# A change to a kernel

A Trainium2 kernel in raw Bass. Each change is traced through the code before it is run; then its result is given, and at the end why.

## The inputs

From the reference program:

~~~python
D_MODEL = 1024
BATCH = 1
SEQ = 256
DEPTH = 2
N_A_LAYERS = DEPTH // 2
RET_HEADS = D_MODEL // 256
RET_DK = 256
RET_DV = 512
RET_CHUNK = 128
ATT_HEADS = D_MODEL // 128
ATT_HD = 128
MOBA_BLOCK = 256
MOBA_TOPK = 3
MOBA_QCHUNK = 16
D_FF = 2816
N_EXPERTS = 8
MOE_TOP_K = 2
D_FF_EXPERT = 3584
ALPHA = (2 * DEPTH) ** 0.25
BETA = (8 * DEPTH) ** -0.25
LN_EPS = 1e-5
GN_EPS = 1e-6
NEG_INF = -1e30
kernel_name = 'hybrid_retnet_moba_yoco_moe'
_drawn_inputs = setup_inputs
def setup_inputs(seed: int = 0) -> dict:
    key = jax.random.key(seed)
    ks = jax.random.split(key, 16)
    D = D_MODEL
    n_a = N_A_LAYERS
    n_b = DEPTH - n_a
    n_dense = (DEPTH + 1) // 2
    n_moe = DEPTH // 2
    qk_w = RET_HEADS * RET_DK
    v_w = RET_HEADS * RET_DV
    def nrm(k, shape, scale):
        return jax.random.normal(k, shape, jnp.float32) * scale
    x = nrm(ks[0], (BATCH, SEQ, D), 1.0)
    ln_g = 1.0 + nrm(ks[1], (DEPTH, 2, D), 0.02)
    ln_b = nrm(ks[2], (DEPTH, 2, D), 0.02)
    col_scale = jnp.concatenate([jnp.ones((2 * qk_w,), jnp.float32),
                                 jnp.full((v_w,), BETA, jnp.float32),
                                 jnp.ones((v_w,), jnp.float32)])
    ret_w_in = nrm(ks[3], (n_a, D, 2 * qk_w + 2 * v_w), D ** -0.5) * col_scale
    ret_gn_g = 1.0 + nrm(ks[4], (n_a, v_w), 0.02)
    ret_gn_b = nrm(ks[5], (n_a, v_w), 0.02)
    ret_w_out = nrm(ks[6], (n_a, v_w, D), BETA * v_w ** -0.5)
    kv_scale = jnp.concatenate([jnp.ones((D,), jnp.float32), jnp.full((D,), BETA, jnp.float32)])
    kv_w = nrm(ks[7], (D, 2 * ATT_HEADS * ATT_HD), D ** -0.5) * kv_scale
    moba_w_q = nrm(ks[8], (n_b, D, ATT_HEADS * ATT_HD), D ** -0.5)
    moba_w_out = nrm(ks[9], (n_b, ATT_HEADS * ATT_HD, D), BETA * D ** -0.5)
    ffn_w_in = nrm(ks[10], (n_dense, D, 2 * D_FF), D ** -0.5)
    ffn_w_out = nrm(ks[11], (n_dense, D_FF, D), BETA * D_FF ** -0.5)
    moe_router = nrm(ks[12], (n_moe, D, N_EXPERTS), D ** -0.5)
    moe_w_in = nrm(ks[13], (n_moe, N_EXPERTS, D, 2 * D_FF_EXPERT), D ** -0.5)
    moe_w_out = nrm(ks[14], (n_moe, N_EXPERTS, D_FF_EXPERT, D), BETA * D_FF_EXPERT ** -0.5)
    return {'x': x, 'ln_g': ln_g, 'ln_b': ln_b,
            'ret_w_in': ret_w_in, 'ret_gn_g': ret_gn_g, 'ret_gn_b': ret_gn_b, 'ret_w_out': ret_w_out,
            'kv_w': kv_w, 'moba_w_q': moba_w_q, 'moba_w_out': moba_w_out,
            'ffn_w_in': ffn_w_in, 'ffn_w_out': ffn_w_out,
            'moe_router': moe_router, 'moe_w_in': moe_w_in, 'moe_w_out': moe_w_out}
def setup_inputs(seed=0):
    import zlib
    import numpy as np
    out = dict(_drawn_inputs(seed))
    spreads = {}
    factors = {'ret_gn_g': 7.605, 'ret_gn_b': 8.0}
    for name, (base, spread) in spreads.items():
        noise = np.random.default_rng([zlib.crc32(name.encode()), seed]).standard_normal(out[name].shape)
        drawn = base * np.exp(spread * noise) if base else spread * noise
        out[name] = __import__('jax').numpy.asarray(drawn.astype(out[name].dtype))
    for name, factor in factors.items():
        out[name] = (out[name] * factor).astype(out[name].dtype)
    return out
~~~

## The kernel

This version passes the check below. Parts that the changes do not touch are left out, as marked.

~~~python
import math
from contextlib import ExitStack
import concourse.bass as bass
import concourse.mybir as mybir
ALU = mybir.AluOpType
ACT = mybir.ActivationFunctionType
AX = mybir.AxisListType
F32 = mybir.dt.float32
F32R = mybir.dt.float32r
U32 = mybir.dt.uint32
I32 = mybir.dt.int32
P = 128
BANK = 512
RAW = 6
SPLIT = 3
# ... lines 16 to 23 left out
def build(nc, x, ln_g, ln_b, ret_w_in, ret_gn_g, ret_gn_b, ret_w_out, kv_w, moba_w_q, moba_w_out,
          ffn_w_in, ffn_w_out, moe_router, moe_w_in, moe_w_out, out):
    _, SEQ, D = x.shape
    T = SEQ // P
    KD = D // P
    DEPTH = ln_g.shape[0]
    ALPHA = (2 * DEPTH) ** 0.25
    RH = D // 256
    VW = ret_w_out.shape[1]
    DV = VW // RH
    RIN = ret_w_in.shape[2]
    AH = D // P
    FF = ffn_w_out.shape[1]
    FB = 256
    NFB = FF // FB
# ... lines 39 to 42 left out
    U_RET_IN = 0
    U_RET_OUT = U_RET_IN + RIN // BANK * 2
    U_FFN = U_RET_OUT + VW // P // 2
    U_KVQ = U_FFN + 3 * NFB
# ... lines 47 to 74 left out
        pair, b, j = phase // (2 * (LAST + 1)), phase // 2 % (LAST + 1), 2 * (phase // (2 * (LAST + 1))) + phase % 2
# ... lines 76 to 103 left out
    Y_AT = {END[j, "out", LAST]: j for j in range(JOBS - 1)}
    SCATTER_AT = {END[j, "out", LAST] + (4 + 4 * t if j < JOBS - 2 else 3 + 3 * t): (j, t) for j in range(JOBS - 1) for t in range(T)}
# ... lines 106 to 113 stand in the diff
    kv_in = kv_w.rearrange("(k p) n -> p k n", p=P)
    q_in = moba_w_q.rearrange("a (k p) n -> p (a k) n", p=P)
# ... lines 116 to 119 left out
    moe_out = moe_w_out.rearrange("a e (k p) n -> p (a e k) n", p=P)
    router_in = moe_router.rearrange("a (k p) n -> p (a k) n", p=P)
# ... lines 122 to 127 stand in the diff
    ctx = ExitStack()
    with ctx:
        def sem(name):
            return ctx.enter_context(nc.semaphore(name))
        map_at = [(nc.sbuf_base + 31) // 32 * 32]
        def place(name, shape, dt=F32, at=None):
            size = (math.prod(shape[1:]) * 4 + 31) // 32 * 32
            line = ALIGN if size >= ALIGN else 32
            start = (map_at[0] + line - 1) // line * line if at is None else at
            assert start + size <= nc.sbuf_usable_end, name
            if at is None:
                map_at[0] = start + size
            return nc.alloc_sbuf_tensor_at(name, shape, dt, offset=start), start
        raw, _ = place("raw", [P, RAW, UNIT])
# ... lines 142 to 149 stand in the diff
        row_sum, _ = place("row_sum", [P, T])
        neg_mean, _ = place("neg_mean", [P, T])
        square_sum, _ = place("square_sum", [P, T])
        std, _ = place("std", [P, T])
        spare, _ = place("spare", [P, 1])
        rstd, _ = place("rstd", [P, T])
        router, _ = place("router", [P, KD, EX])
        iota_expert, _ = place("iota_expert", [P, EX])
        area = map_at[0]
        qkT, _ = place("qkT", [P, 2 * KD, SEQ])
        zT_hi, zT_at = place("zT_hi", [P, VW // P, SEQ], F32R)
        vals, vals_at = place("vals", [P, RH, T, DV])
        zT_lo, _ = place("zT_lo", [P, VW // P, SEQ], F32R, at=vals_at)
        gated, _ = place("gated", [P, RH, T, DV])
        decay, _ = place("decay", [P, RH, SEQ])
        attT, _ = place("attT", [P, 2, 3 * P])
        gn, _ = place("gn", [P, 2, 2, DV])
        normed, _ = place("normed", [P, T, DV])
        gstats, _ = place("gstats", [P, T, 6])
        gmv, _ = place("gmv", [P, T, 2])
        gstd, _ = place("gstd", [P, T])
        grstd, _ = place("grstd", [P, T])
        map_at[0] = area
        ln_gb, ln_gb_at = place("ln_gb", [P, 2, D])
        ones, _ = place("ones", [P, P])
        before, _ = place("before", [P, P])
        iota_slot, _ = place("iota_slot", [P, P])
        iota_twice, _ = place("iota_twice", [P, 2, HALF])
        merge, _ = place("merge", [P, HALF])
        key_low, _ = place("key_low", [P, EX])
        capacity, _ = place("capacity", [P, EX])
        key_limit, _ = place("key_limit", [P, EX])
# ... lines 182 to 184 left out
        centred, _ = place("centred", [P, T, D], at=shared)
        act2, _ = place("act2", [P, 2 * FB])
        hid2, _ = place("hid2", [P, 2 * FB])
        fT_hi, _ = place("fT_hi", [P, 2, 2, SEQ], F32R)
        fT_lo, _ = place("fT_lo", [P, 2, 2, SEQ], F32R)
        att_v, _ = place("att_v", [P, D // BANK, T, BANK])
        kqT, _ = place("kqT", [P, 2 * KD, SEQ])
        prob, _ = place("prob", [P, T, AH, SEQ])
        pT, _ = place("pT", [P, 2, 3 * P])
        neg_max, _ = place("neg_max", [P, T, AH])
        psum_p, _ = place("psum_p", [P, T, AH])
        inv_p, _ = place("inv_p", [P, T, AH])
        map_at[0] = shared
        h_hi, _ = place("h_hi", [P, T, D], F32R)
        h_lo, _ = place("h_lo", [P, T, D], F32R)
# ... lines 200 to 202 left out
        ln_last, _ = place("ln_last", [P, 2, D], at=xT_at)
        whi_more, _ = place("whi_more", [P, UNIT], F32R, at=ln_gb_at)
        xg_again, _ = place("xg_again", [P, KD, 2, P], F32R, at=ln_gb_at)
        wlo_more, _ = place("wlo_more", [P, UNIT], F32R)
        xg_small = [place(f"xg_small{i}", [P, KD, P], F32R)[0] for i in range(2)]
        act4, act4_at = place("act4", [P, W])
        rows4, _ = place("rows4", [P, W], at=act4_at)
        act_small, _ = place("act_small", [P, BANK], at=past_at)
        gT_hi, gT_at = place("gT_hi", [P, 8, P], F32R)
        gT_last, _ = place("gT_last", [P, 8, P], F32R, at=gT_at)
        gT_lo, gT_lo_at = place("gT_lo", [P, 8, P], F32R)
        gT_small, gT_small_at = place("gT_small", [P, 8, P], F32R)
        y_hi_last, _ = place("y_hi_last", [P, D], F32R, at=gT_lo_at)
        y_lo_last, _ = place("y_lo_last", [P, D], F32R, at=gT_small_at)
        sel, _ = place("sel", [P, 2, T, 2 * P], F32R)
        selT = [place(f"selT{i}", [P, T * P], F32R)[0] for i in range(2)]
        logits, _ = place("logits", [P, T, EX])
        top, _ = place("top", [P, T, 8])
        top_i, _ = place("top_i", [P, T, 8], U32)
        top_f, _ = place("top_f", [P, 2, T])
        hot, _ = place("hot", [P, 2, T, EX])
        hot_w, _ = place("hot_w", [P, 2, T, EX])
        member, _ = place("member", [P, T, EX])
        two, _ = place("two", [P, 4, T])
        slot_expert, _ = place("slot_expert", [P, T, EX])
        gate_expert, _ = place("gate_expert", [P, T, EX])
        slot_of, _ = place("slot_of", [P, T, 2 * EX])
        gate_of, _ = place("gate_of", [P, T, 1 + EX])
        key, _ = place("key", [P, EX])
        key_sorted, _ = place("key_sorted", [P, EX])
        expert_at, _ = place("expert_at", [P, EX], U32)
        expert_f, _ = place("expert_f", [P, EX])
        is_at, _ = place("is_at", [P, EX, EX])
        by_position, _ = place("by_position", [P, T, EX, EX])
        excess, _ = place("excess", [P, EX])
        most, _ = place("most", [P, 1])
        over, _ = place("over", [P, 1], I32)
        more_raw, _ = place("more_raw", [P, MRAW - RAW, UNIT])
        ps = ctx.enter_context(nc.psum_tensor("ps", [P, 8, BANK], F32))
# ... lines 242 to 249 left out
        gn_landed = [sem(f"gn_landed{i}") for i in range(RH)]
# ... lines 251 to 256 left out
        decay_exp = sem("decay_exp")
        decay_ready = sem("decay_ready")
# ... lines 259 to 264 stand in the diff
        ret_y = sem("ret_y")
        gn_var = sem("gn_var")
# ... lines 267 to 279 left out
        f_silu = sem("f_silu")
        f_mul = sem("f_mul")
        fT_done = sem("fT_done")
        fT_hi_done = sem("fT_hi_done")
        fT_lo_done = sem("fT_lo_done")
# ... lines 285 to 289 left out
        scores_read = sem("scores_read")
# ... lines 291 to 339 left out
            return u + RAW * r
        def unit_done(eng, u, r):
# ... lines 342 to 349 stand in the diff
            if u >= RAW or not isinstance(r, int):
                sp.wait_ge(lo_done, number(u - back + 1, r))
            dst = raw[:, u % RAW, :].rearrange("p (k n) -> p k n", k=rows)
            sp.dma_start(dst, src).then_inc(landed[u % RAW], 16)
# ... lines 354 to 356 left out
        def write_hi(act, u, r, src):
            if u >= SPLIT:
                act.wait_ge(unit_used, number(u - SPLIT + 1, r))
            nc.scalar.activation(whi[:, u % SPLIT, :], src, ACT.Copy).then_inc(hi_done, 1)
        def split_lo(dve, u, r=0):
            write_lo(dve, u, r, raw[:, u % RAW, :])
        def write_lo(dve, u, r, src):
            dve.wait_ge(hi_done, number(u + 1, r))
            nc.vector.tensor_tensor(wlo[:, u % SPLIT, :], src,
                                    whi[:, u % SPLIT, :].bitcast(F32), ALU.subtract).then_inc(lo_done, 1)
# ... lines 367 to 409 left out
        block = ctx.enter_context(nc.Block())
# ... lines 411 to 485 left out
        def _(pool):
# ... lines 487 to 509 left out
            pool.wait_ge(decay_exp, RH)
            pool.affine_select(out=decay[:, :, :], in_=decay[:, :, :], compare_op=ALU.is_ge, fill=0.0, base=0,
                               pattern=[[0, RH], [1, SEQ]], channel_multiplier=-1).then_inc(decay_ready, 1)
            for head in range(RH):
                for t in range(T):
# ... lines 515 to 517 left out
                    pool.tensor_tensor(g, g, normed[:, t, :], ALU.mult).then_inc(z_ready, 1)
                if head + 2 < RH:
                    load_gn(head + 2)
            pool.wait_ge(score_done, RH)
# ... lines 522 to 532 left out
            for t in range(T):
                pool.affine_select(out=past[:, t, :], in_=past[:, t, :], compare_op=ALU.is_ge, fill=NEVER,
                                   base=t * P, pattern=[[-1, SEQ]], channel_multiplier=1).then_inc(tables, 1)
            pool.iota(iota_twice[:, :, :], pattern=[[0, 2], [1, HALF]], base=1, channel_multiplier=0,
                      allow_small_or_imprecise_dtypes=True).then_inc(moe_tables, 1)
            pool.tensor_tensor(merge[:, :], ident[:, 0:HALF], ident[:, HALF:P], ALU.add).then_inc(moe_tables, 1)
# ... lines 539 to 550 left out
            def select(q, t, small, position):
                if small:
                    dst, table = sel[:, q % 2, t, P:2 * P], iota_twice[:, :, :].rearrange("p a n -> p (a n)")
                else:
                    dst, table = sel[:, q % 2, t, 0:P], iota_slot[:, :]
# ... lines 556 to 566 left out
        @block.scalar
        def _(act):
            def drain_xT(n, t):
                for g in (2 * t, 2 * t + 1):
                    c = 4 * (g % 2)
                    act.wait_ge(filled, FILLED_XT[n] + g + 1)
                    nc.scalar.activation(xT_hi[:, c:c + 4, t * P:(t + 1) * P], bank(x_bank(n, t) + g % 2, 4),
                                         ACT.Copy).then_inc(act_drained, 1)
# ... lines 575 to 583 stand in the diff
                nc.scalar.activation(zT_hi[:, 4 * head:4 * head + 4, t * P:(t + 1) * P], bank(7, 4),
                                     ACT.Copy).then_inc(zT_hi_done, 1)
# ... lines 586 to 590 left out
            def norm_std(n, t):
                act.wait_ge(ln_square, T * n + t + 1)
                nc.scalar.activation(std[:, t:t + 1], square_sum[:, t:t + 1], ACT.Sqrt, scale=1.0 / D,
# ... lines 594 to 622 left out
            for head in range(RH):
                nc.scalar.activation(decay[:, head, :], decay[:, head, :], ACT.Exp,
                                     scale=math.log1p(-2.0 ** (-5 - head))).then_inc(decay_exp, 1)
            drain_xT(0, 0)
            drain_xT(0, 1)
            for i in range(PIECES):
                w = slice(i * UNIT // PIECES, (i + 1) * UNIT // PIECES)
                act.wait_ge(first_piece[i] if i < PIECES - 1 else landed[0], 16)
                nc.scalar.activation(whi[:, 0, w], raw[:, 0, w], ACT.Copy).then_inc(first_hi if i < PIECES - 1 else hi_done, 1)
            for u in range(1, AHEAD):
# ... lines 633 to 641 stand in the diff
            for s in range(12):
                u, c = U_RET_IN + QK_UNITS + 4 + s, 2 + s // 2
                if s % 2 == 1 and c < RH:
                    drain_block(u, 0, vals[:, c, 0, :], 2 + 2 * (c % 2))
                elif s % 2 == 1:
                    unit_done(act, u, 0)
                    nc.scalar.activation(gated[:, c - RH, :, :], ps[:, 2 + 2 * (c % 2):4 + 2 * (c % 2), :],
                                         ACT.Silu).then_inc(silu_g, 1)
# ... lines 650 to 652 left out
                if s >= 2 and s % 2 == 0 and (s - 2) // 2 < RH:
                    act.wait_ge(gn_var, T * ((s - 2) // 2 + 1))
                    nc.scalar.activation(gstd[:, :], gmv[:, :, 1], ACT.Sqrt, bias=eps[:, 1:2]).then_inc(gn_std, 1)
            for u in range(U_RET_OUT, U_FFN - AHEAD):
                if u < U_RET_OUT + T:
                    drain_zT_hi(T * (RH - 1) + u - U_RET_OUT)
                split_hi(act, u + AHEAD)
            norm_between(0, U_FFN)
            def drain_fT(b, buf=0):
                if b is None:
                    act.wait_ge(fT_done, 1)
                    nc.scalar.activation(fT_hi[:, buf], bank(2, 2), ACT.Copy).then_inc(fT_hi_done, 1)
                else:
                    act.wait_ge(f_mul, b + 1)
                    nc.scalar.activation(fT_hi[:, buf].rearrange("p c n -> p (c n)"), hid2[:, :],
                                         ACT.Copy).then_inc(fT_hi_done, 1)
            def ffn_pair(r, first=False, last=False):
                for half in range(2):
                    u, b = U_FFN + 2 + 3 * half, 2 * r + half + 1
# ... lines 672 to 683 stand in the diff
                                 ACT.Silu).then_inc(f_silu, 1)
            split_hi(act, U_FFN + 1 + AHEAD)
            ffn_pair(0, first=True)
# ... lines 687 to 689 left out
            norm_between(1, U_KVQ)
            def copy_pT(head):
                act.wait_ge(pT_done, head + 1)
                nc.scalar.activation(pT[:, 0, :], ps[:, 6, 0:3 * P], ACT.Copy).then_inc(pT_act, 1)
            for s in range(12):
                u, pair = U_KVQ + s, (s - 2) // 2
                if s == 11:
                    copy_pT(0)
# ... lines 698 to 705 stand in the diff
                    split_hi(act, u + AHEAD)
            for pair in range(AH // 2):
                if pair + 1 < AH // 2:
# ... lines 709 to 712 left out
                nc.scalar.activation(xT_hi[:, 2 * pair:2 * pair + 2, :], bank(pair % 2, 2),
                                     ACT.Copy).then_inc(oT_hi_done, 1)
                if pair == 2:
                    split_hi(act, U_ATT_OUT + AHEAD)
            def drain_router_xT(t):
                act.wait_ge(filled, FILLED_XT[3] + 2 * t + 1)
                nc.scalar.activation(xT[:, 0:4, t * P:(t + 1) * P], bank(6, 4), ACT.Copy).then_inc(act_drained, 1)
            def split_h(t):
                act.wait_ge(h_ready, T * 2 + t + 1)
                nc.scalar.activation(h_hi[:, t, :], h[:, t, :], ACT.Copy).then_inc(h_hi_done, 1)
# ... lines 723 to 735 left out
            def copy_first():
                for g in (0, 2):
                    act.wait_ge(gathered_first, g + 1)
                    nc.scalar.activation(xg_big[0][:, 2 * g:2 * g + 2, :, :].rearrange("p k s n -> p (k s n)"),
                                         ps[:, 4 + g, :], ACT.Copy).then_inc(first_act, 1)
            def moe_hi(n):
                if n < MOE_UNITS:
                    moe_landed(act, n)
                    if n != SPLIT:
                        act.wait_ge(unit_used, U_MOE + n - (MSPLIT if n > SPLIT else SPLIT) + 1)
                    nc.scalar.activation(moe_split(n)[0], moe_raw(n), ACT.Copy).then_inc(hi_done, 1)
            def again_hi(p, i):
                if i < JOB_UNITS:
                    again_landed(act, p, i)
                    act.wait_ge(unit_used, U_AGAIN + i - SPLIT + 1 + JOB_UNITS * p)
                    nc.scalar.activation(whi[:, i % SPLIT, :], raw[:, i % RAW, :], ACT.Copy).then_inc(hi_done, 1)
            def moe_unit_done(n):
                act.wait_ge(unit_used, U_MOE + n + 1)
            def silu_gate(half):
                nc.scalar.activation(act4[:, half * BANK:(half + 1) * BANK], ps[:, half, :], ACT.Silu).then_inc(big_silu, 1)
            def hidden_hi(half, at):
                nc.scalar.activation(gT_hi[:, 4 * half:4 * half + 4, :], bank(at, 4), ACT.Copy).then_inc(big_hi, 1)
            def copy_rows(n):
                if n in GATE_AT:
# ... lines 760 to 762 left out
                    for half in range(BLOCK_UNITS[b] // 2):
                        nc.scalar.activation(rows4[:, half * BANK:(half + 1) * BANK], ps[:, half, :],
                                             ACT.Copy).then_inc(gate_copied, 1)
                if n in UP_AT:
# ... lines 767 to 769 left out
                    for half in range(BLOCK_UNITS[b] // 2):
                        nc.scalar.activation(rows4[:, half * BANK:(half + 1) * BANK], ps[:, 2 + half, :],
                                             ACT.Copy).then_inc(up_copied, 1)
# ... lines 773 to 783 left out
            def small_drains(n):
                if n in GATE_TURN_AT:
# ... lines 786 to 790 left out
                    nc.scalar.activation(act_small[:, 0:w], ps[:, 0, 0:w], ACT.Silu).then_inc(small_silu, 1)
# ... lines 792 to 799 left out
            def copy_selT(j, at):
                act.wait_ge(selT_done, j + 1)
                nc.scalar.activation(selT[1 if at == 7 else j % 2][:, :], ps[:, at, 0:T * P], ACT.Copy).then_inc(selT_ready, 1)
            def copy_first_small():
                for g in range(2):
                    act.wait_ge(gathered, g + 1)
                    nc.scalar.activation(xg_small[0][:, 4 * g:4 * g + 4, :], bank(6 + g, 4),
                                         ACT.Copy).then_inc(small_copied, 1)
            def copy_gathered(pair, k):
                src = ps[:, 1, 0:2 * (P + HALF)].rearrange("p (s n) -> p s n", s=2)
                act.wait_ge(gathered, gathers(pair) + k + 1)
                nc.scalar.activation(xg_big[pair % 2][:, k, :, :], src[:, :, 0:P], ACT.Copy).then_inc(big_copied, 1)
                nc.scalar.activation(xg_small[pair % 2][:, k, :].rearrange("p (s n) -> p s n", s=2), src[:, :, P:P + HALF],
                                     ACT.Copy).then_inc(small_copied, 1)
            def drain_y(done, at, to):
                act.wait_ge(unit_used, done)
                for half in range(2):
                    nc.scalar.activation(to[:, half * BANK:(half + 1) * BANK], ps[:, at + half, :],
                                         ACT.Copy).then_inc(y_hi_done, 1)
# ... lines 819 to 821 left out
            for n in range(MOE_UNITS):
# ... lines 823 to 828 left out
                if n in (1, 5):
# ... lines 830 to 832 left out
                    nc.scalar.activation(h[:, n // 5, :], h[:, n // 5, :], ACT.Copy, scale=ALPHA).then_inc(h_scaled, 1)
# ... lines 834 to 845 left out
            with act.If(more > 0):
                with act.Fori(0, JOBS) as p:
                    for k in range(KD):
                        act.wait_ge(gathered, GATHERS + k + 1 + KD * p)
                        nc.scalar.activation(xg_again[:, k, :, :].rearrange("p s n -> p (s n)"), ps[:, 7, 0:2 * P],
                                             ACT.Copy).then_inc(big_copied, 1)
# ... lines 852 to 871 left out
        def _(dve):
# ... lines 873 to 877 left out
            def lo_of(dst, src, hi):
                return nc.vector.tensor_tensor(dst, src, hi.bitcast(F32), ALU.subtract)
            def drain_xT(n, t):
                for g in (2 * t, 2 * t + 1):
                    c = 4 * (g % 2)
                    dve.wait_ge(act_drained, DR_XT[n] + g + 1)
                    lo_of(xT_lo[:, c:c + 4, t * P:(t + 1) * P], bank(x_bank(n, t) + g % 2, 4),
                          xT_hi[:, c:c + 4, t * P:(t + 1) * P]).then_inc(dve_drained, 1)
# ... lines 886 to 894 stand in the diff
                        dve.wait_ge(tile0_summed, n + 1)
                    else:
                        unit_done(dve, LAST_SUM[n], 0)
                    then(nc.vector.scalar_tensor_tensor(out=h[:, t, :], in0=h[:, t, :], scalar=ALPHA,
                                                        in1=ps[:, 2 + 2 * t:4 + 2 * t, :].rearrange("p b n -> p (b n)"),
                                                        op0=ALU.mult, op1=ALU.add, accum_out=row_sum[:, t:t + 1]))
                nc.vector.tensor_scalar(neg_mean[:, t:t + 1], row_sum[:, t:t + 1], -1.0 / D, None,
                                        ALU.mult).then_inc(ln_mean, 1)
# ... lines 903 to 905 left out
                then(nc.vector.scalar_tensor_tensor(out=centred[:, t, :], in0=h[:, t, :], scalar=neg_mean[:, t:t + 1],
                                                    in1=(ln_last if n == 3 else ln_gb)[:, 0, :], op0=ALU.add, op1=ALU.mult))
            def norm_end(n, t):
# ... lines 909 to 911 left out
                for c in range(0, D, w):
                    nc.vector.scalar_tensor_tensor(out=h[:, t, c:c + w], in0=centred[:, t, c:c + w],
                                                   scalar=rstd[:, t:t + 1], in1=(ln_last if n == 3 else ln_gb)[:, 1, c:c + w],
                                                   op0=ALU.mult, op1=ALU.add).then_inc(h_ready, 1)
# ... lines 916 to 928 left out
            for i in range(PIECES):
# ... lines 930 to 934 left out
                lo_of(wlo[:, 0, w], raw[:, 0, w], whi[:, 0, w]).then_inc(first_lo if i < PIECES - 1 else lo_done, 1)
            for u in range(1, AHEAD):
# ... lines 937 to 945 stand in the diff
            def decayed(head):
                dve.wait_ge(score_done, head + 1)
# ... lines 948 to 951 left out
                for a, b, c in ((0, SEQ, 0), (SEQ, SEQ + P, 0)):
                    nc.vector.scalar_tensor_tensor(out=attT[:, head % 2, a:b], in0=ps[:, 6, a:b],
                                                   scalar=256.0 ** -0.5, in1=decay[:, head, c:c + b - a],
                                                   op0=ALU.mult, op1=ALU.mult).then_inc(att_ready, 1)
# ... lines 956 to 960 left out
            def group_norm(head):
# ... lines 962 to 964 left out
                for t in range(T):
                    if head >= 1:
                        dve.wait_ge(z_ready, T * (head - 1) + t + 1)
                    nc.vector.scalar_tensor_tensor(out=normed[:, t, :], in0=ps[:, t, :],
                                                   scalar=gmv[:, t, 0:1], in1=gn[:, head % 2, 0, :],
                                                   op0=ALU.subtract, op1=ALU.mult).then_inc(y_read, 1)
                    dve.wait_ge(y_read, T * head + t + 1)
                    nc.vector.scalar_tensor_tensor(out=normed[:, t, :], in0=normed[:, t, :],
                                                   scalar=grstd[:, t:t + 1], in1=gn[:, head % 2, 1, :],
                                                   op0=ALU.mult, op1=ALU.add).then_inc(norm_ready, 1)
# ... lines 975 to 995 left out
            for u in range(U_RET_OUT, U_FFN - AHEAD):
                if u < U_RET_OUT + T:
                    drain_zT_lo(T * (RH - 1) + u - U_RET_OUT)
                split_lo(dve, u + AHEAD)
            norm_between(0, U_FFN)
            def drain_fT(b, buf=0):
                if b is None:
                    dve.wait_ge(fT_hi_done, 1)
                    lo_of(fT_lo[:, buf], bank(2, 2), fT_hi[:, buf]).then_inc(fT_lo_done, 1)
                else:
                    dve.wait_ge(fT_hi_done, b + 1)
                    lo_of(fT_lo[:, buf].rearrange("p c n -> p (c n)"), hid2[:, :],
                          fT_hi[:, buf].rearrange("p c n -> p (c n)")).then_inc(fT_lo_done, 1)
            def ffn_pair(r, first=False, last=False):
                for half in range(2):
# ... lines 1011 to 1026 stand in the diff
                                    act2[:, :].rearrange("p (t n) -> p t n", t=T), ps[:, 0:2, FB:2 * FB],
                                    ALU.mult).then_inc(f_mul, 1)
            split_lo(dve, U_FFN + 1 + AHEAD)
            ffn_pair(0, first=True)
# ... lines 1031 to 1033 left out
            norm_between(1, U_KVQ)
            def scores(pair):
                dve.wait_ge(s_done, pair + 1)
                for t in range(T):
                    w = P * (t + 1)
                    for i in range(2):
# ... lines 1040 to 1046 stand in the diff
                for t in range(T):
                    ins = nc.vector.tensor_reduce(neg_max[:, t, 2 * pair:2 * pair + 2],
                                                  prob[:, t, 2 * pair:2 * pair + 2, 0:P * (t + 1)], AX.X, ALU.max,
                                                  negate=True)
                ins.then_inc(max_ready, 1)
            def probabilities(pair):
                dve.wait_ge(p_exp, 2 * T * (pair + 1))
                then(nc.vector.reciprocal(inv_p[:, :, 2 * pair:2 * pair + 2], psum_p[:, :, 2 * pair:2 * pair + 2]))
                for t in range(T):
                    for head in (2 * pair, 2 * pair + 1):
                        p = prob[:, t, head, 0:P * (t + 1)]
                        ins = nc.vector.tensor_scalar(p, p, inv_p[:, t, head:head + 1], None, ALU.mult)
# ... lines 1059 to 1063 left out
            for s in range(12):
                u, pair = U_KVQ + s, (s - 3) // 2
                if s == 11:
# ... lines 1067 to 1074 stand in the diff
                    scores((s - 4) // 2)
                elif s >= 5:
                    probabilities((s - 5) // 2)
            for pair in range(AH // 2):
# ... lines 1079 to 1083 left out
                lo_of(xT_lo[:, 2 * pair:2 * pair + 2, :], bank(pair % 2, 2),
                      xT_hi[:, 2 * pair:2 * pair + 2, :]).then_inc(oT_lo_done, 1)
            split_lo(dve, U_ATT_OUT + AHEAD)
            def drain_router_xT(t):
                dve.wait_ge(filled, FILLED_XT[3] + 2 * t + 2)
                nc.vector.tensor_copy(xT[:, 4:8, t * P:(t + 1) * P], bank(7, 4)).then_inc(dve_drained, 1)
# ... lines 1090 to 1103 left out
            def experts_of(t):
# ... lines 1105 to 1112 left out
                nc.vector.tensor_tensor(member[:, t, :], hot[:, 0, t, :], hot[:, 1, t, :], ALU.add).then_inc(member_ready, 1)
# ... lines 1114 to 1122 left out
            def again_lo(p, i):
                if i < JOB_UNITS:
                    dve.wait_ge(hi_done, U_AGAIN + i + 1 + JOB_UNITS * p)
                    lo_of(wlo[:, i % SPLIT, :], raw[:, i % RAW, :], whi[:, i % SPLIT, :]).then_inc(lo_done, 1)
# ... lines 1127 to 1279 left out
        def _(pe):
            def passes(dst, a_hi, a_lo, b_hi, b_lo, start, stop):
                pe.matmul(dst, a_hi, b_hi, start=start, stop=False, skip_group_check=True)
                pe.matmul(dst, a_hi, b_lo, start=False, stop=False, skip_group_check=True)
                return pe.matmul(dst, a_lo, b_hi, start=False, stop=stop, skip_group_check=True)
            def unit_ready(u, r=0):
                pe.wait_ge(lo_done, number(u + 1, r))
            def transposes_x(n, t):
# ... lines 1288 to 1292 left out
                if t == 1:
                    if n in (1, 2):
                        pe.wait_ge(dve_drained, DR_XT[n] + 2)
                    elif n == 3:
                        drained(DR_XT[n] + 1)
# ... lines 1298 to 1302 left out
            def xT_ready(n, t):
                pe.wait_ge(dve_drained, DR_XT[n] + 2 * t + 2)
# ... lines 1305 to 1319 left out
            def column_unit(u, r, at):
                if u > 0:
                    unit_ready(u, r)
                for c in range(2):
                    for k in range(KD):
                        if u == 0 and c == 0 and k % (KD // PIECES) == 0:
                            if k < KD - KD // PIECES:
                                pe.wait_ge(first_lo, k // (KD // PIECES) + 1)
# ... lines 1328 to 1335 stand in the diff
                pe.wait_ge(dve_drained, n)
            def out_product(u, r, a_hi, a_lo, first, last_k):
                unit_ready(u, r)
                for t in range(T):
                    last = out_product_tile(u, t, a_hi, a_lo, first, last_k)
                last.then_inc(unit_used, 1)
            def out_product_tile(u, t, a_hi, a_lo, first, last_k, chunks=(0, 1)):
                tok = slice(t * P, (t + 1) * P)
                for c in chunks:
                    for half in range(2):
                        w = slice((2 * c + half) * BANK, (2 * c + half + 1) * BANK)
                        last = passes(ps[:, 2 + 2 * t + half, :], a_hi[:, c, tok], a_lo[:, c, tok],
# ... lines 1348 to 1370 left out
            for t in range(T):
                transposes_x(0, t)
# ... lines 1373 to 1385 stand in the diff
            for i in range(QK_UNITS, QK_UNITS + 4):
                ret_row_unit(i)
            def ret_scores(head):
                q, k = 2 * head, KD + 2 * head
                for c in range(2):
                    pe.matmul(ps[:, 6, 0:SEQ], qkT[:, k + c, 0:P], qkT[:, q + c, :],
                              start=(c == 0), stop=(c == 1))
                for c in range(2):
                    last = pe.matmul(ps[:, 6, SEQ:SEQ + P], qkT[:, k + c, P:SEQ], qkT[:, q + c, P:SEQ],
# ... lines 1395 to 1426 left out
            pe.wait_ge(silu_g, RH)
# ... lines 1428 to 1432 left out
            pe.wait_ge(zT_lo_done, T * (RH - 1))
# ... lines 1434 to 1456 left out
            def transposes_f():
                pe.wait_ge(f_mul, 1)
                for c in range(2):
                    for t in range(T):
                        at = t * FB + c * P
                        last = pe.transpose(ps[:, 2, (2 * c + t) * P:(2 * c + t + 1) * P],
                                            hid2[:, at:at + P], ident[:, :])
                last.then_inc(fT_done, 1)
# ... lines 1465 to 1474 stand in the diff
            first_block(1, U_FFN, ffn_in_tile)
            ffn_pair(0, first=True)
# ... lines 1477 to 1479 left out
            pe.wait_ge(fT_lo_done, NFB - 1)
            out_product_end([U_KVQ - 2, U_KVQ - 1], [(fT_hi[:, i], fT_lo[:, i]) for i in range(2)], 2,
# ... lines 1482 to 1495 stand in the diff
            def transposes_p(head):
                pe.wait_ge(p_ready, head // 2 + 1)
                for c, piece in enumerate((prob[:, 0, head, 0:P], prob[:, 1, head, 0:P], prob[:, 1, head, P:SEQ])):
                    last = pe.transpose(ps[:, 6 + head % 2, c * P:(c + 1) * P], piece, ident[:, :])
# ... lines 1500 to 1515 stand in the diff
                return xT_hi[:, 2 * i:2 * i + 2], xT_lo[:, 2 * i:2 * i + 2]
            for head in range(AH):
# ... lines 1518 to 1525 stand in the diff
                o = ps[:, pair % 2, (head % 2) * SEQ:(head % 2 + 1) * SEQ]
                v = slice((head % 4) * P, (head % 4 + 1) * P)
                pe.matmul(o, att_v[:, head // 4, 0, v], pT[:, head % 2, 0:SEQ], start=True, stop=False,
                          skip_group_check=True)
                last = pe.matmul(o[:, P:SEQ], att_v[:, head // 4, 1, v], pT[:, head % 2, SEQ:SEQ + P],
                                 start=False, stop=True, skip_group_check=True)
                if head % 2 == 1:
                    last.then_inc(o_done, 1)
                if head + 2 < AH:
# ... lines 1535 to 1538 left out
            pe.wait_ge(oT_lo_done, AH // 2 - 1)
# ... lines 1540 to 1543 left out
            for t in range(T):
# ... lines 1545 to 1548 left out
                drained(DR_XT[3] + t + 1)
# ... lines 1550 to 1558 left out
            pe.matmul(ps[:, 3, 0:EX], before[:, :], member[:, 1, :], start=False, stop=True,
                      skip_group_check=True).then_inc(rank_done, 1)
# ... lines 1561 to 1781 left out
~~~

## The check

Each version is built for the chip and then run in the instruction-level simulator with its race detector on. The run must end, and the outputs must be finite and agree with the reference within bounds. A version can fail by a data race, a semaphore race, a deadlock, NaN or inf, wrong values, a read of memory that it has not written, or a refusal by the build. The simulator fills memory that was never written with NaN and refuses most reads of bytes that still belong to an earlier tile.

## Change 1, to the kernel above

~~~diff
--- before.py
+++ after.py
@@ -106,8 +106,7 @@
     ADD_AT = {n + 1: jt for n, jt in SCATTER_AT.items()}
     FIRST_GATHER = 5
     assert len(GATHER_AT) == KD * (JOBS // 2 - 1) and max(ADD_AT) == len(STREAM) and max(SMALL_LO_AT) < len(STREAM)
-    QK_DRAINED = 4 + RH
-    DR_XT = [0, QK_DRAINED + RH, QK_DRAINED + RH + 4, QK_DRAINED + RH + 14]
+    DR_XT = [0, 4 + RH, 4 + RH + 4, 4 + RH + 10]
     FILLED_XT = [0, 4, 8, 12]
     ret_in = ret_w_in.rearrange("a (k p) n -> p (a k) n", p=P)
     ret_out = ret_w_out.rearrange("a (k p) n -> p (a k) n", p=P)
@@ -122,6 +121,7 @@
     x_rows = x.rearrange("b (t p) d -> p (b t) d", p=P)
     out_rows = out.rearrange("b (t p) d -> p (b t) d", p=P)
     KVQ_DRAINED = DR_XT[2] + 4
+    WIDE_BANKS = [(2, 3), (4, 5), (6, 7)]
     LAST_SUM = [U_FFN - 1, U_KVQ - 1, U_MOE - 1]
     IN_SLOTS = 24
     QK_UNITS = 8
@@ -142,8 +142,8 @@
         whi, _ = place("whi", [P, SPLIT, UNIT], F32R)
         wlo, _ = place("wlo", [P, SPLIT, UNIT], F32R)
         h, _ = place("h", [P, T, D])
-        xT_hi, xT_at = place("xT_hi", [P, KD, SEQ], F32R)
-        xT_lo, _ = place("xT_lo", [P, KD, SEQ], F32R)
+        xT_both, xT_at = place("xT_both", [P, 2, KD, SEQ], F32R)
+        xT_hi, xT_lo = xT_both[:, 0], xT_both[:, 1]
         xT, _ = place("xT", [P, KD, SEQ], at=xT_at)
         ident, _ = place("ident", [P, P])
         eps, _ = place("eps", [P, 2])
@@ -259,6 +259,12 @@
         filled = sem("filled")
         act_drained = sem("act_drained")
         dve_drained = sem("dve_drained")
+        wide_low = sem("wide_low")
+        wide_summed = sem("wide_summed")
+        gate_low = sem("gate_low")
+        gate_summed = sem("gate_summed")
+        up_low = sem("up_low")
+        up_summed = sem("up_summed")
         score_done = sem("score_done")
         att_ready = sem("att_ready")
         silu_g = sem("silu_g")
@@ -342,8 +348,8 @@
             eng.wait_ge(unit_used, number(u + 1, r))
         def bank(n, k):
             return ps[:, n, :].rearrange("p (k n) -> p k n", k=k)
-        def score_banks(pair):
-            return [(0, 1), (6, 7), (0, 1), (4, 5)][pair]
+        def wide(n, low):
+            return ps[:, n:n + 2, low * SEQ:(low + 1) * SEQ]
         def x_bank(n, t):
             return 0 if n == 0 and t == 1 else 6
         def load_unit(sp, u, r, src, rows, back=RAW):
@@ -575,9 +581,10 @@
             def drain_block(u, r, dst, at):
                 unit_done(act, u, r)
                 nc.scalar.activation(dst, ps[:, at, :], ACT.Copy).then_inc(act_drained, 1)
-            def drain_columns(u, dst, at):
+            def copy_low(u, dst, at, scale=1.0):
                 unit_done(act, u, 0)
-                nc.scalar.activation(dst, bank(at, 2), ACT.Copy).then_inc(act_drained, 1)
+                nc.scalar.activation(dst.rearrange("p (c n) -> p c n", c=2), wide(at, 1), ACT.Copy,
+                                     scale=scale).then_inc(wide_low, 1)
             def drain_zT_hi(n):
                 head, t = n // T, n % T
                 act.wait_ge(zT_done, n + 1)
@@ -633,9 +640,11 @@
                 split_hi(act, u)
             for i in range(QK_UNITS + 4):
                 u = U_RET_IN + i
-                if i < QK_UNITS and i % 2 == 0:
-                    drain_columns(u, qkT[:, i:i + 2, :], 2 + i % 4)
-                elif i >= QK_UNITS and i % 2 == 1:
+                if i < QK_UNITS:
+                    if i >= 2:
+                        act.wait_ge(wide_summed, i - 1)
+                    copy_low(u, normed[:, i % 2, :], WIDE_BANKS[i % 3][0])
+                elif i % 2 == 1:
                     block = (i - QK_UNITS) // 2
                     drain_block(u, 0, vals[:, block, 0, :], 2 + 2 * (block % 2))
                 split_hi(act, u + AHEAD)
@@ -672,12 +681,23 @@
                     split_hi(act, u + AHEAD, r)
                     drain_fT(None if first and half == 0 else b - 1)
                     unit_done(act, u, r)
-                    nc.scalar.activation(act2[:, :], ps[:, 6 * (1 - half), :], ACT.Silu).then_inc(f_silu, 1)
+                    act.wait_ge(f_mul, b)
+                    nc.scalar.activation(act2[:, :].rearrange("p (c n) -> p c n", c=2), wide(6, 1),
+                                         ACT.Copy).then_inc(gate_low, 1)
+                    act.wait_ge(gate_summed, b)
+                    nc.scalar.activation(act2[:, :], act2[:, :], ACT.Silu).then_inc(f_silu, 1)
                     if last and half == 1:
+                        low_up(u, b, r)
                         drain_fT(b, 1)
                     split_hi(act, u + 1 + AHEAD, r)
                     if not (last and half == 1):
+                        low_up(u, b, r)
                         split_hi(act, u + 2 + AHEAD, r)
+            def low_up(u, b, r):
+                unit_done(act, u + 1, r)
+                act.wait_ge(fT_lo_done, b)
+                nc.scalar.activation(hid2[:, :].rearrange("p (c n) -> p c n", c=2), wide(0, 1),
+                                     ACT.Copy).then_inc(up_low, 1)
             split_hi(act, U_FFN + AHEAD)
             unit_done(act, U_FFN + 1, 0)
             nc.scalar.activation(act2[:, :].rearrange("p (t n) -> p t n", t=T), ps[:, 0:2, 0:FB],
@@ -698,8 +718,10 @@
                     exps(3)
                 if s in (1, 11):
                     drain_block(u, 0, att_v[:, s // 6, 0, :], 2)
-                elif 2 <= s < 10 and s % 2 == 0:
-                    drain_columns(u, kqT[:, 2 * pair:2 * pair + 2, :], 4)
+                elif 2 <= s < 10:
+                    if s >= 4:
+                        act.wait_ge(wide_summed, QK_UNITS + s - 3)
+                    copy_low(u, (act2, hid2)[s % 2][:, :], 4 + 2 * (s % 2), P ** -0.5 if s % 2 else 1.0)
                 if s in (5, 7, 9):
                     exps((s - 5) // 2)
                 if s < 11:
@@ -886,9 +908,11 @@
             def drain_block(u, r, dst, at):
                 unit_done(dve, u, r)
                 nc.vector.tensor_copy(dst, ps[:, at, :]).then_inc(dve_drained, 1)
-            def drain_columns(u, dst, at, scale):
-                unit_done(dve, u, 0)
-                nc.vector.tensor_scalar(dst, bank(at, 2), scale, None, ALU.mult).then_inc(dve_drained, 1)
+            def add_low(n, dst, low, at, scale=1.0):
+                dve.wait_ge(wide_low, n + 1)
+                nc.vector.scalar_tensor_tensor(out=dst, in0=wide(at, 0), scalar=scale,
+                                               in1=low.rearrange("p (c n) -> p c n", c=2),
+                                               op0=ALU.mult, op1=ALU.add).then_inc(wide_summed, 1)
             def norm_mean(n, t):
                 if n < 3:
                     if t == 0:
@@ -937,9 +961,10 @@
                 split_lo(dve, u)
             for i in range(QK_UNITS + 4):
                 u = U_RET_IN + i
-                if i < QK_UNITS and i % 2 == 1:
-                    drain_columns(u, qkT[:, KD + i - 1:KD + i + 1, :], 2 + i % 4, 1.0)
-                elif i >= QK_UNITS and i % 2 == 1:
+                if i < QK_UNITS:
+                    at = KD * (i % 2) + i // 2 * 2
+                    add_low(i, qkT[:, at:at + 2, :], normed[:, i % 2, :], WIDE_BANKS[i % 3][0])
+                elif i % 2 == 1:
                     block = (i - QK_UNITS) // 2
                     drain_block(u, 0, vals[:, block, 1, :], 3 + 2 * (block % 2))
                 split_lo(dve, u + AHEAD)
@@ -1011,16 +1036,24 @@
                     u, b = U_FFN + 2 + 3 * half, 2 * r + half + 1
                     split_lo(dve, u + AHEAD, r)
                     drain_fT(None if first and half == 0 else b - 1)
-                    unit_done(dve, u + 1, r)
-                    dve.wait_ge(f_silu, b + 1)
-                    dve.wait_ge(fT_lo_done, b)
-                    nc.vector.tensor_tensor(hid2[:, :], act2[:, :], ps[:, 6 * (1 - half) + 1, :],
-                                            ALU.mult).then_inc(f_mul, 1)
+                    dve.wait_ge(gate_low, b)
+                    add_part(act2, 6).then_inc(gate_summed, 1)
                     if last and half == 1:
+                        multiply(b)
                         drain_fT(b, 1)
                     split_lo(dve, u + 1 + AHEAD, r)
                     if not (last and half == 1):
+                        multiply(b)
                         split_lo(dve, u + 2 + AHEAD, r)
+            def add_part(part, at):
+                part = part[:, :].rearrange("p (c n) -> p c n", c=2)
+                return nc.vector.tensor_tensor(part, part, wide(at, 0), ALU.add)
+            def multiply(b):
+                dve.wait_ge(up_low, b)
+                add_part(hid2, 0).then_inc(up_summed, 1)
+                dve.wait_ge(up_summed, b)
+                dve.wait_ge(f_silu, b + 1)
+                nc.vector.tensor_tensor(hid2[:, :], act2[:, :], hid2[:, :], ALU.mult).then_inc(f_mul, 1)
             split_lo(dve, U_FFN + AHEAD)
             dve.wait_ge(f_silu, 1)
             nc.vector.tensor_tensor(hid2[:, :].rearrange("p (t n) -> p t n", t=T),
@@ -1040,7 +1073,7 @@
                         head = 2 * pair + i
                         ins = nc.vector.scalar_tensor_tensor(out=prob[:, t, head, 0:w], in0=past[:, t, 0:w],
                                                              scalar=-2.0 ** (-8.0 / AH * (head + 1)),
-                                                             in1=ps[:, score_banks(pair)[1 - t], i * w:(i + 1) * w],
+                                                             in1=ps[:, 1 - t, i * w:(i + 1) * w],
                                                              op0=ALU.mult, op1=ALU.add)
                 ins.then_inc(scores_read, 1)
                 dve.wait_ge(scores_read, pair + 1)
@@ -1067,8 +1100,10 @@
                     copy_pT(1)
                 if s in (1, 11):
                     drain_block(u, 0, att_v[:, s // 6, 1, :], 3)
-                elif 3 <= s < 10 and s % 2 == 1:
-                    drain_columns(u, kqT[:, AH + 2 * pair:AH + 2 * pair + 2, :], 5, P ** -0.5)
+                elif 2 <= s < 10:
+                    at = AH * (s % 2) + (s - 2) // 2 * 2
+                    add_low(QK_UNITS + s - 2, kqT[:, at:at + 2, :], (act2, hid2)[s % 2][:, :], 4 + 2 * (s % 2),
+                            P ** -0.5 if s % 2 else 1.0)
                 if s < 11:
                     split_lo(dve, u + AHEAD)
                 if s >= 4 and s % 2 == 0:
@@ -1328,8 +1363,10 @@
                             else:
                                 unit_ready(0)
                         w = slice(k * FB + c * P, k * FB + (c + 1) * P)
-                        last = passes(ps[:, at, c * SEQ:(c + 1) * SEQ], whi[:, u % SPLIT, w], wlo[:, u % SPLIT, w],
-                                      xT_hi[:, k, :], xT_lo[:, k, :], k == 0, k == KD - 1)
+                        pe.matmul(ps[:, at + c, :].rearrange("p (s n) -> p s n", s=2), whi[:, u % SPLIT, w],
+                                  xT_both[:, :, k, :], start=k == 0, stop=False, skip_group_check=True)
+                        last = pe.matmul(ps[:, at + c, SEQ:2 * SEQ], wlo[:, u % SPLIT, w], xT_hi[:, k, :],
+                                         start=False, stop=k == KD - 1, skip_group_check=True)
                 last.then_inc(unit_used, 1)
             def drained(n):
                 pe.wait_ge(act_drained, n)
@@ -1373,13 +1410,15 @@
             warm_up(WARM[1])
             xT_ready(0, 1)
             for i in range(QK_UNITS):
-                if i >= 4:
-                    pe.wait_ge((act_drained, dve_drained)[i % 2], 4 + (i - 4) // 2 + 1)
-                column_unit(U_RET_IN + i, 0, 2 + i % 4)
+                if i >= len(WIDE_BANKS):
+                    pe.wait_ge(wide_summed, i - len(WIDE_BANKS) + 1)
+                column_unit(U_RET_IN + i, 0, WIDE_BANKS[i % 3][0])
             def ret_row_unit(i):
                 block = (i - QK_UNITS) // 2
-                if i % 2 == 0 and block < RH + 2:
-                    drained(4 + RH - 2 + block + 1)
+                if i % 2 == 0 and block < 2:
+                    pe.wait_ge(wide_summed, QK_UNITS - 1 + block)
+                elif i % 2 == 0 and block < RH + 2:
+                    drained(4 + block - 1)
                 elif i % 2 == 0:
                     pe.wait_ge(silu_g, block - RH - 1)
                 project_unit(U_RET_IN + i, 0, i % 2, (2 + 2 * (block % 2), 3 + 2 * (block % 2)))
@@ -1465,10 +1504,15 @@
             def ffn_pair(r, first=False, last=False):
                 for half in range(2):
                     u, b = U_FFN + 2 + 3 * half, 2 * r + half + 1
-                    column_unit(u, r, 6 * (1 - half))
+                    if not (first and half == 0):
+                        pe.wait_ge(gate_summed, b - 1)
+                    column_unit(u, r, 6)
                     if first and half == 0:
                         transposes_f()
-                    column_unit(u + 1, r, 6 * (1 - half) + 1)
+                        pe.wait_ge(f_mul, 1)
+                    else:
+                        pe.wait_ge(up_summed, b - 1)
+                    column_unit(u + 1, r, 0)
                     if not (last and half == 1):
                         pe.wait_ge(fT_lo_done, b)
                         out_product(u + 2, r, fT_hi[:, 0], fT_lo[:, 0], first and half == 0, False)
@@ -1482,14 +1526,14 @@
                             (fT_lo_done, NFB))
             first_block(2, U_KVQ, lambda u, part, t: project_tile(u, part, t, 2 + t))
             def att_scores(pair):
-                drained(KVQ_DRAINED + 1 + pair + 1)
-                if pair == 2:
-                    pe.wait_ge(scores_read, 1)
+                pe.wait_ge(wide_summed, QK_UNITS + 2 * pair + 2)
+                if pair >= 1:
+                    pe.wait_ge(scores_read, pair)
                 for t in (1, 0):
                     w = P * (t + 1)
                     for i in range(2):
                         head = 2 * pair + i
-                        last = pe.matmul(ps[:, score_banks(pair)[1 - t], i * w:(i + 1) * w],
+                        last = pe.matmul(ps[:, 1 - t, i * w:(i + 1) * w],
                                          kqT[:, AH + head, t * P:(t + 1) * P], kqT[:, head, 0:w],
                                          start=True, stop=True)
                 last.then_inc(s_done, 1)
@@ -1500,16 +1544,15 @@
                 last.then_inc(pT_done, 1)
             for pair in range(AH // 2):
                 if pair >= 1:
-                    pe.wait_ge(act_drained, KVQ_DRAINED + 1 + pair)
+                    pe.wait_ge(wide_summed, QK_UNITS + 2 * pair - 1)
                 column_unit(U_KVQ + 2 + 2 * pair, 0, 4)
                 if pair >= 1:
                     att_scores(pair - 1)
-                column_unit(U_KVQ + 3 + 2 * pair, 0, 5)
+                column_unit(U_KVQ + 3 + 2 * pair, 0, 6)
             for part in range(2):
                 project_unit(U_KVQ + 10 + part, 0, part, (2, 3))
                 if part == 0:
                     att_scores(AH // 2 - 1)
-                    pe.wait_ge(scores_read, 2)
                     transposes_p(0)
                     transposes_p(1)
             def oT_chunks(i):
@@ -1518,8 +1561,8 @@
                 pe.wait_ge((pT_act, pT_dve)[head % 2], head // 2 + 1)
                 pair = head // 2
                 if head == 4:
-                    drained(KVQ_DRAINED + AH // 2 + 2)
-                if head == 2:
+                    drained(KVQ_DRAINED + 2)
+                if head == 0:
                     pe.wait_ge(scores_read, AH // 2)
                 if head % 2 == 0 and pair >= 2:
                     pe.wait_ge(oT_lo_done, pair - 1)
~~~

### Trace

1. Hunks in order.
- `DR_XT` becomes [0, 8, 12, 18]; `QK_DRAINED` goes; `KVQ_DRAINED` = 16; `WIDE_BANKS` = (2,3), (4,5), (6,7).
- `xT_hi`, `xT_lo` become halves of `xT_both`.
- Six new semaphores; `score_banks` replaced by `wide`.
- ACT: `copy_low` into `normed`, `act2`, `hid2`; FFN gate and up copies (`gate_low`, `up_low`).
- DVE: `add_low`, `add_part`, `multiply`; scores read banks 1, 0.
- PE: `column_unit` writes two banks with two matmuls per k; new waits in the QK loop, `ret_row_unit`, `ffn_pair`, `att_scores`, the KVQ loop, the head loop; `pe.wait_ge(scores_read, 2)` removed.

2. `column_unit`. Bank `at + c` is viewed [P, 2, 256], 512 fp32, one bank; the moving operand `xT_both[:, :, k, :]` is [P, 2, 256] with outer step 2048 elements. Columns 0:256 get whi·x_hi, columns 256:512 get whi·x_lo plus wlo·x_hi. `start=k == 0` sits only on the first matmul, which writes the whole bank. The Trainium skill, "PSUM — Partial Sum Buffer", states that a matmul write sets the bits of its columns and a later one without `first_mm` adds there, so the second matmul accumulates. `wide(n, low)` is [P, 2 banks, 256], matching `c`. Low plus high gives the three former passes.

3. Drain counts. xT drains give 4, the RH = 4 `vals` drains give 8 = `DR_XT[1]`, then 12, then 16 = `KVQ_DRAINED`, two `att_v` drains give 18 = `DR_XT[3]`. `drained(4 + block - 1)` for block 2 is 5, the drain of block 0 in banks 2, 3. `drained(KVQ_DRAINED + 2)` = 18 is the s = 11 drain. All agree.

4. QK loop. Unit i uses banks 2, 4, 6, 2, 4, 6, 2, 4 and the next. PE waits `wide_summed >= i - 2`: for i = 3 that is 1, the add of unit 0, itself behind `wide_low`. ACT at i = 2 waits `wide_summed >= 1` before reusing `normed[:, 0]`; at i = 7 it waits 6, the add of unit 5. DVE waits `wide_low >= i + 1`, so ACT and DVE never read a bank together. Banks 6, 7 at i = 2 held the x transposes, read before `xT_ready(0, 1)` passes. Block 0 waits 7 (unit 6, banks 2, 3), block 1 waits 8 (unit 7, banks 4, 5). `ret_scores` writes bank 6 after these waits, covering unit 5. `normed` is rewritten in `group_norm` behind `score_done`, which follows the wait for 8. No slot is overwritten early.

5. Deadlock in QK? ACT trip i needs unit i, then issues `split_hi(u + AHEAD)`; PE unit i needs the split issued at trip i − AHEAD and the add of trip i − 3, both earlier trips. The waits point backward.

6. FFN, b = 1. PE: `column_unit(u, r, 6)`, `transposes_f()` behind `f_mul >= 1`, then banks 0, 1 after the first multiply read them. Banks 6, 7 held the n = 1 transposes; the waits of `first_block` are left out. ACT waits `f_mul >= 1` before overwriting `act2`, then `gate_summed >= 1`, Silu, `f_silu` = 2. `low_up` overwrites `hid2` after `fT_lo_done >= 1`, which follows `fT_hi_done`, `fT_done`, so the transposes' read of `hid2` is over. DVE `multiply(1)` waits `up_low`, `up_summed`, `f_silu >= 2`, raising `f_mul` to 2.

7. FFN, b = 2 and b = 10 (NFB = 11). PE waits `gate_summed >= b - 1` for banks 6, 7 and `up_summed >= b - 1` for banks 0, 1. `drain_fT(b - 1)` waits `f_mul >= b`, reached by `multiply(b - 1)`. Does it overwrite `fT_hi` under `out_product` of b − 1? In the new ACT order `split_hi(u + AHEAD)` comes just before it, and `write_hi` waits `unit_used >= u + AHEAD - SPLIT + 1`; the out unit is u − 1 and needs `unit_used >= u`, which holds for AHEAD = 2. The value of AHEAD is left out; with SPLIT = 3, 2 is the value that `split_hi(U_FFN + 1 + AHEAD)` before `ffn_pair(0)` allows. For b = 10: `low_up` waits `fT_lo_done >= 10`, from `drain_fT(9)`; `drain_fT(10, 1)` waits `f_mul >= 11`, given by `multiply(10)`.

8. FFN cycle? PE unit u + 1 needs its low half, issued one trip earlier. Out unit u + 2 is split ahead of `low_up`. No loop closes.

9. KVQ, s = 2..9. Even s uses banks 4, 5 and `act2`; odd s banks 6, 7 and `hid2`. Add numbers are 9 at s = 2 up to 16 at s = 9. ACT at s = 4 waits 8 + 1 = 9, the add of s = 2. PE pair 1, banks 4, 5 waits 9. For banks 6, 7 at pair 1, `att_scores(0)` has waited 10, the add of s = 3. Pair 0 writes banks 4..7 after `first_block(2)`, whose waits on xT are left out; xT depends on the norm that read banks 2..5, and on the last FFN product, so `act2`, `hid2` are free. The scale is applied to both halves for odd s.

10. Scores in banks 0, 1. `att_scores(pair)` waits `scores_read >= pair`. DVE runs `scores(p)` at s = 4 + 2p after `add_low` and `split_lo(u + AHEAD)`. At s = 4, `add_low` needs unit 4, issued before `att_scores(0)`; `att_scores(0)` needs add 10 from s = 3. `att_scores(1)` needs add 12 (s = 5), unit 5, whose split came at an earlier s. `att_scores(3)` needs 16 and `scores_read >= 3`, given at s = 8; unit 10 was split by s = 8. `exps` at s = 5 follows `copy_low` of unit 5 and needs `scores(0)`, from s = 4. No cycle.

11. Removed `scores_read >= 2`. `transposes_p(0)`, `(1)` write banks 6, 7, last read by add 16, which `att_scores(3)` waits for. The first `o` write to bank 0 waits `scores_read >= 4` at head 0. Both reuses are ordered.

12. Operands. `add_low` and `add_part` take one PSUM input each, fp32, from partition 0; same-engine reads are guarded by `up_summed` and `gate_summed`. `xT` and `ln_last` alias `xT_at`; `xT_both` spans the same 16 KiB. The semaphore list is partly left out, so no total is formed.

13. Weighing. No race, cycle or count mismatch follows from the printed lines. The riskiest new access is the PE write to banks 6, 7 for pair ≥ 1, which has no wait of its own and is closed by `pe.wait_ge(wide_summed, QK_UNITS + 2 * pair + 2)` in `att_scores`. Remaining risk lies in left-out waits and in the two-dimensional moving operand. The forecast is a pass.

Verdict before the run: it passes the check (chance of passing: 77 in 100).

### Result

The version passed the check. It also gave the right result on a Trainium2 chip.

## Why change 1 passed

A near version read memory that it had not written, or went out of bounds:

~~~text
RuntimeError: Attempt to read data for sbuf tensor xT_both_56 (id: 13) accessed memory that's potentially conflicting with
  - xT_hi_53 (line 140, 
~~~

From that version to this one:

~~~diff
--- before.py
+++ after.py
@@ -143,8 +143,7 @@
         wlo, _ = place("wlo", [P, SPLIT, UNIT], F32R)
         h, _ = place("h", [P, T, D])
-        xT_hi, xT_at = place("xT_hi", [P, KD, SEQ], F32R)
-        xT_lo, _ = place("xT_lo", [P, KD, SEQ], F32R)
+        xT_both, xT_at = place("xT_both", [P, 2, KD, SEQ], F32R)
+        xT_hi, xT_lo = xT_both[:, 0], xT_both[:, 1]
         xT, _ = place("xT", [P, KD, SEQ], at=xT_at)
-        xT_both, _ = place("xT_both", [P, 2, KD, SEQ], F32R, at=xT_at)
         ident, _ = place("ident", [P, P])
         eps, _ = place("eps", [P, 2])
~~~

The weakest place is the new moving operand `xT_both[:, :, k, :]` in `column_unit`, which reads the high and low halves of xT in one matmul. It holds because of `xT_hi, xT_lo = xT_both[:, 0], xT_both[:, 1]`: the writers in `drain_xT` (the `activation` into `xT_hi[...]`, `lo_of(xT_lo[...], ...)`) now write views of the tensor `xT_both`, so the name that is read is the name that was written.

The near version placed `xT_hi` and `xT_lo` as tensors of their own and laid `xT_both` over them with `at=xT_at`. No printed line writes under the name `xT_both` there, and the message names the pair: a read of `xT_both_56` conflicting with `xT_hi_53`. The rule is the checker's, stated with the check and shown by the message: most reads of bytes that still belong to another tensor are refused. On a chip that overlay would likely have read the intended bytes, each half being 8 × 256 × 4 = 8192 bytes (not run).

The alias `xT` at `xT_at` remains in the passing kernel; `drain_router_xT` writes `xT[...]` under its own name, and its readers are left out. The two-bank accumulation rests on `start=k == 0` covering all 512 columns, as the Trainium skill's "PSUM — Partial Sum Buffer" describes; the chip run gave the right result.

The trace in hindsight. Steps 2, 4 and 9 to 11 carried the forecast: accumulation flags, `wide_summed` counts 9 to 16, and bank reuse all recount. The risk the near version exposes, who writes `xT_both` under that name, was only touched in steps 1 and 12 and never asked; step 13 named banks 6, 7 as riskiest instead. Step 7 guessed AHEAD = 2, and the reason it gave does not single that value out: with AHEAD = 3, `split_hi(act, U_FFN + 1 + AHEAD)` would wait `unit_used >= U_FFN + 2`, which `unit_done(act, U_FFN + 1, 0)` has already reached; steps 6 and 9 rested on the left-out waits of `first_block`; step 12 formed no semaphore total. The pass settles the two-dimensional moving operand and the semaphore count, and shows no race at those left-out waits in this run.

To carry over. When two SBUF tensors are joined so that one instruction reads both, check that the writers write through views of the joined tensor; most reads of a new tensor placed over the old ones with `at=` and only read are refused by the simulator.
